# A change to a kernel

A Trainium2 kernel in raw Bass. Each change is traced through the code before it is run; then its result is given, and at the end why.

## The inputs

From the reference program:

~~~python
D_MODEL = 2048
BATCH = 1
SEQ = 256
DEPTH = 2
CHUNK = 64
N_MIXERS = 2
Q_BLOCK = 128
MLA_HEADS = 16
QK_NOPE = 128
QK_ROPE = 64
V_HEAD = 128
Q_LORA = 512
KV_LORA = 512
ROPE_THETA = 10000.0
MLA_QK = QK_NOPE + QK_ROPE
MLA_WIDTH = MLA_HEADS * V_HEAD
MLA_IN = Q_LORA + KV_LORA + QK_ROPE + MLA_WIDTH
ML_HEADS = 8
ML_QK = 128
ML_V = 256
ML_QK_WIDTH = ML_HEADS * ML_QK
ML_WIDTH = ML_HEADS * ML_V
CONV_W = 4
ML_IN = 2 * ML_QK_WIDTH + 2 * ML_WIDTH + 2 * ML_HEADS + ML_WIDTH
ALPHA = (2 * DEPTH) ** 0.25
BETA = (8 * DEPTH) ** -0.25
EPS = 1e-6
DEPTH_2 = 1
HEAD_DIM = 128
N_HEADS_A = D_MODEL // 256
N_KV_A = max(1, N_HEADS_A // 4)
N_HEADS_B = D_MODEL // 256
GRID_W = 64
NA_ROWS = 8
NA_COLS = 16
ROPE_AXIS_DIM = HEAD_DIM // 2
D_FF = -(-(8 * D_MODEL) // (3 * 256)) * 256
NORM_EPS = 1e-6
D_IN = sum(IN_SPLITS)
_drawn_inputs = setup_inputs
def setup_inputs(seed=0):
    out = dict(first_inputs(seed))
    for name, value in second_inputs(seed + 1).items():
        if name != "x":
            out[name + "_2"] = value
    return out
def setup_inputs(seed=0):
    import zlib
    import numpy as np
    out = dict(_drawn_inputs(seed))
    spreads = {}
    factors = {'mla_q_norm': 8.0,
     'mla_kv_norm': 8.0,
     'ml_conv_b': 8.0,
     'ml_head_norm': 8.0,
     'b_ada_2': 3.21,
     'norm1_w_2': 8.0,
     'q_norm_w_2': 8.0,
     'k_norm_w_2': 8.0,
     'nat_rpb_2': 8.0,
     'norm2_w_2': 3.644}
    for name, (base, spread) in spreads.items():
        noise = np.random.default_rng([zlib.crc32(name.encode()), seed]).standard_normal(out[name].shape)
        drawn = base * np.exp(spread * noise) if base else spread * noise
        out[name] = __import__('jax').numpy.asarray(drawn.astype(out[name].dtype))
    for name, factor in factors.items():
        out[name] = (out[name] * factor).astype(out[name].dtype)
    return out
~~~

## The kernel

This version passes the check below. Parts that the changes do not touch are left out, as marked.

~~~python
from contextlib import ExitStack
import concourse.bass as bass
from concourse import mybir
import numpy as np
ALU = mybir.AluOpType
ACT = mybir.ActivationFunctionType
AX_X = mybir.AxisListType.X
F32 = mybir.dt.float32
F32R = mybir.dt.float32r
I32 = mybir.dt.int32
P = 128
SEQ = 256
TOK = SEQ // P
D = 2048
KD = D // P
COLS = 1024
HALF = 512
# ... lines 18 to 20 left out
MLA_H, NOPE, ROPE, LORA = 16, 128, 64, 512
MLA_SCALE = float(NOPE + ROPE) ** -0.5
ALPHA = 4.0 ** 0.25
ML_H, ML_QK, ML_V = 8, 128, 256
# ... lines 25 to 30 left out
D_FF = 5632
KF = D_FF // P
FFN_PASSES = D_FF // HALF
PACK = {}
for _name, _n in (("q_norm", 4), ("kv_norm", 4), ("ln_w0", 16), ("ln_b0", 16), ("head_norm", 16), ("conv_w", 64),
                  ("conv_b", 16), ("norm1", 16), ("norm2", 16), ("c", 16)):
    PACK[_name] = (sum(n for _, n in PACK.values()), _n)
# ... lines 38 to 44 stand in the diff
B_Z = B_C + 16
B_QR = B_Z + 16
# ... lines 47 to 61 left out
B_FFN = B_WO + 32
B_DOWN = B_FFN + 16 * FFN_PASSES
# ... lines 64 to 88 left out
LAST_BLOCK = {"c": B_Z, "z1": B_QR, "qr": B_QN, "qn0": B_QN + 4, "qn1": B_KN, "kn0": B_KN + 4, "kn1": B_V,
              "v0": B_V + 4, "v1": B_Z0, "z0": B_MO, "mo0": B_MO + 16, "mo1": B_CONV, "mlq": B_CONV + 16,
              "mlk": B_VOZ, "lo0": B_LO + 16, "lo1": B_QA, "qa": B_KVA, "kva": B_QB, "qb": B_KB, "kb": B_VB,
              "vb": B_MERGE, "wo0": B_WO + 16, "wo1": B_FFN, "down0": B_DOWN + KF, "down1": B_DOWN + 2 * KF}
for _n, _name in enumerate(("mv0", "mv1", "mo_0", "mo_1", "mz0", "mz1")):
# ... lines 94 to 97 left out
for _p in range(FFN_PASSES):
    LAST_BLOCK[f"ffn{_p}"] = B_FFN + 16 * (_p + 1)
BANKS_BEFORE = {_name: 4 * _n for _n, _name in enumerate(
    ("cT", "x1Ta", "x1Tb", "yTa", "yTb", "hTa", "hTb", "mTa", "mTb", "h2Ta", "h2Tb"))}
TURN_COUNT = {}
# ... lines 103 to 110 stand in the diff
    ADA_BESIDE[f"ffn{_p}"] = 8
CASTS = {}
# ... lines 113 to 136 left out
def two_block_kernel(nc, positions, x, xT, pack, const, gate_b, qk_norm, rpbT, mla_w_in, mla_w_qb, mla_w_kvb,
# ... lines 138 to 141 left out
    with ExitStack() as ctx:
        def at(name, kb, shape, dt=F32):
            return nc.alloc_sbuf_tensor_at(name, shape, dt, offset=BASE + int(kb * K))
# ... lines 145 to 153 left out
        acc_g = at("acc_g", 104, [P, D])
# ... lines 155 to 164 left out
        z_tok = at("z_tok", 152, [P, TOK, D])
# ... lines 166 to 179 left out
        qkT = at("qkT", 144, [P, ML_H, 2, SEQ])
        h_tok = at("h_tok", 144, [P, ML_H, TOK, ML_V])
        mv = at("mv", 160, [P, TOK, ML_H, ML_V + 1])
        conv_tmp = at("conv_tmp", 177, [P, 8, SEQ])
# ... lines 184 to 194 stand in the diff
        ybH = at("ybH", 152, [P, N_A, SEQ], F32R)
        kbT = at("kbT", 160, [P, N_A, SEQ])
# ... lines 197 to 205 left out
        merged = sig_a
        FH = at("FH", 112, [P, KF, SEQ], F32R)
# ... lines 208 to 213 stand in the diff
        ident = at("ident", 204, [P, P])
        ones = at("ones", 204.5, [P, P])
        pk = at("pk", 205, [P, N_PACK])
        c_act = at("c_act", 206, [P, 16])
        mods = at("mods", 206.0625, [P, 2, 16])
        A_col = at("A_col", 206.1875, [P, 16])
        st = at("st", 206.25, [P, TOK, 4, 6])
# ... lines 221 to 239 left out
        sin_t = at("sin_t", 108.5, [P, TOK, 32])
        pos_i = at("pos_i", 108.75, [P, TOK], I32)
# ... lines 242 to 248 stand in the diff
        gF = at("gF", 132, [8, SEQ])
        gM = at("gM", 133, [8, SEQ])
        causal = at("causal", 134, [P, SEQ])
        G_col = at("G_col", 135, [P, TOK, ML_H])
        E_col = at("E_col", 135.0625, [P, TOK, ML_H])
# ... lines 254 to 262 left out
        ps = ctx.enter_context(nc.psum_tensor("ps", [P, 8 * HALF], F32))
# ... lines 264 to 274 left out
        ada_used = sem("ada_used")
# ... lines 276 to 279 left out
        def ev(name):
            if name not in events:
                events[name] = sem("e_" + name)
            return events[name]
# ... lines 284 to 318 left out
        def landed(n, j):
            two = max(0, min(n + 1, B_DOWN) - B_FFN)
            two = (two + RING - 1 - j) // RING if two > 0 else 0
            return 16 * (n // RING + 1 + two)
        def acc_part(u):
            vec, part = u // 4, (u % 4) * HALF
# ... lines 325 to 327 left out
        flat = "p a b -> p (a b)"
# ... lines 329 to 340 left out
        def _(sp):
            def rows(w, k):
                return w[bass.ds(k * P, P), :] if not isinstance(k, int) else w[k * P:(k + 1) * P, :]
            def stream(n0, nb, source):
                first = 0
                if n0 == 0:
                    for j in range(RING):
                        dst, src = source(j, j)
                        if j == 0:
                            sp.dma_start(dst[:, HALF:COLS], src[:, HALF:COLS]).then_inc(w_landed[j], 16)
                        else:
                            sp.dma_start(dst, src).then_inc(w_landed[j], 16)
# ... lines 353 to 355 left out
                    for j in range(RING, nb):
                        if j % RING == 0:
                            load_x(j // RING + 1)
                        dst, src = source(j, j % RING)
                        sp.wait_ge(lo_ready, j - RING + 1)
                        sp.dma_start(dst, src).then_inc(w_landed[j % RING], 16)
                    return
                with sp.Fori(first, nb // RING) as g:
                    for j in range(RING):
                        dst, src = source(RING * g + j, j)
                        sp.wait_ge(lo_ready, n0 + RING * g + j - RING + 1)
                        sp.dma_start(dst, src).then_inc(w_landed[j], 16)
# ... lines 368 to 393 left out
            def load(name, dst, src):
                sp.dma_start(dst, src).then_inc(ev(name), 16)
# ... lines 396 to 420 left out
            def cst(name):
                o, n = CONST[name]
                return const[:, o:o + n]
# ... lines 424 to 471 left out
            for c in range(2):
                for q in range(c, 2):
                    cols_ = slice(q * COLS + c * HALF, q * COLS + (c + 1) * HALF)
                    sp.wait_ge(ev(f"result{q}"), 2 + c - q)
                    sp.dma_start(out[0, P:2 * P, cols_], X[:, 1, cols_]).then_inc(ev("stored"), 16)
            sp.wait_ge(ev("stored"), 96)
        @block.gpsimd
        def _(pool):
            def load(name, dst, src):
                pool.dma_start(dst, src).then_inc(ev(name), 16)
            def cst(name, p0=0, p1=P):
                o, n = CONST[name]
                return const[p0:p1, o:o + n]
            def bcast(dst, row):
                return dst, row.partition_broadcast(P)
            def ada_units(u0, u1):
                def four(u, g, wait):
                    for j in range(RING):
                        if wait:
                            pool.wait_ge(ada_used, 16 * u + (RING * g + (j - RING + 1)))
# ... lines 492 to 508 left out
            load("pack", pk[:, :], pack)
            load("ident", ident[:, :], cst("ident"))
            load("pos", pos_i[:, :], positions)
            load("inv_freq", inv_freq[:, :], cst("inv_freq"))
            init_acc(acc_s[:, :, :].rearrange(flat), 0, 2 * D, 8)
            for half in range(2):
                load("gate_bias", gate_bias[32 * half:32 * half + 8, :], gate_b[8 * half:8 * half + 8, :])
            pool.wait_ge(block_done, 8)
            load("small1", small_raw[:, :, :],
# ... lines 518 to 522 left out
            for half in range(2):
                load("small2", small_raw[:, :, 32 * half:32 * half + 8],
                     ml_w_in[0][:, 6144 + 8 * half:6152 + 8 * half].rearrange("(k p) n -> p k n", p=P))
            init_acc(acc_g[:, :], 2 * D, D, 12)
# ... lines 527 to 532 stand in the diff
                     rpbT[:, :, 5 - half:5 - half + REL_R])
                for end, r0 in enumerate((0, PAD_ROWS + REL_C)):
                    load("padded", padded[half, r0:r0 + PAD_ROWS, :].rearrange("j c -> (j c)")
                         .rearrange("(p n) -> p n", p=32), cst("zeros", 64 * half + 32 * end, 64 * half + 32 * end + 32))
# ... lines 537 to 540 left out
            init_acc(acc_s[:, :, :].rearrange(flat), 3 * D, 2 * D, 20)
            pool.wait_ge(ev("padded"), 96)
            for qc in range(GRID_W):
                src = bass.AP(padded.tensor, padded.offset + (GRID_W - 1 - qc) * row,
                              [[(2 * GRID_W - 1) * row, 2], [1, GRID_W * row]])
                load("bias", na_bias[qc::GRID_W, :, :, :].rearrange("p c h i -> p (c h i)"), src)
            ada_units(12, 20)
            pool.wait_ge(*complete("mTa"))
            init_acc(acc_g[:, :], 5 * D, D, 24)
            ada_units(20, N_UNITS)
            pool.wait_ge(*complete("ffn10"))
            load("final_row", *bcast(final_row[:, :], final_w))
        @block.scalar
        def _(act):
# ... lines 555 to 559 left out
            def hi_block(n, j, count):
                act.wait_ge(w_landed[j], count)
                if not isinstance(n, int) or n >= RING:
                    act.wait_ge(block_done, n - RING + 1)
                nc.scalar.copy(hi[:, j, :], raw[:, j, :]).then_inc(hi_ready, 1)
# ... lines 565 to 598 left out
            def whole(name, dst, scale=1.0, width=4 * HALF):
                g = turn(name)
                src = ps[:, g:g + width]
                (nc.scalar.mul(dst, src, scale) if scale != 1.0 else nc.scalar.copy(dst, src)) \
                    .then_inc(freed_sem["act"], 1)
            def operand_part(names, part, event, gain, shift, after_second=lambda: None, after_fourth=lambda: None):
                name = names[part]
                g = grp(name)
                for k in range(8):
                    kk = 8 * part + k
# ... lines 609 to 616 left out
                    ins = nc.scalar.activation(tmp[:, (kk % 4) * SEQ:(kk % 4 + 1) * SEQ],
                                               ps[:, g + k * SEQ:g + (k + 1) * SEQ], ACT.Identity,
# ... lines 619 to 624 stand in the diff
                    nc.scalar.activation(scratch(tok, q), X[:, tok, q * COLS:(q + 1) * COLS], ACT.Square,
                                         accum_out=ss[:, 2 * q + tok:2 * q + tok + 1]).then_inc(ev("x_squares"), 1)
            def rms_tile(n, squares):
                act.wait_ge(ev("x_squares"), squares)
                act.wait_ge(ev("rms"), n)
                for q in range(2):
                    c = slice(q * COLS, (q + 1) * COLS)
                    nc.scalar.mul(h_norm[:, 0, c], X[:, 0, c], ry[:, 0:1]).then_inc(ev("h_norm0"), 1)
            def x_hi(q):
                act.wait_ge(ev(f"xT{q}"), 16)
                nc.scalar.copy(XH[:, x_part(q), :], xT_raw[:, x_part(q), :]).then_inc(ev("x_hi"), 1)
# ... lines 636 to 638 left out
            nc.scalar.copy(hi[:, 0, 0:HALF], raw[:, 0, 0:HALF]).then_inc(ev("hi0_half"), 1)
            act.wait_ge(w_landed[0], 16)
            nc.scalar.copy(hi[:, 0, HALF:COLS], raw[:, 0, HALF:COLS]).then_inc(hi_ready, 1)
# ... lines 642 to 645 left out
            def inputs_before(b):
                if b % RING == 0:
                    x_hi(b // RING + 1)
                if b == 15:
                    act.wait_ge(ev("small1"), 16)
                    nc.scalar.copy(small_parts[:, :, 0, :], small_raw[:, :, :]).then_inc(ev("small_hi"), 1)
# ... lines 652 to 664 left out
            def key_rope_before(b):
                if b == 9:
                    act.wait_ge(*complete("kr"))
                    nc.scalar.copy(krf[:, :], ps[:, grp("kr"):grp("kr") + SEQ]).then_inc(freed_sem["act"], 1)
# ... lines 669 to 709 left out
            def mla_copy(h):
# ... lines 711 to 713 left out
                nc.scalar.copy(probT[:, :], ps[:, mla_turned:mla_turned + 3 * P]).then_inc(A1["copied"], 1)
            def mla_hi(h):
                act.wait_ge(A1["backed"], h + 1)
                nc.scalar.copy(YH[:, mla_head(h), :], ps[:, mla_back:mla_back + SEQ]).then_inc(A1["hi"], 1)
# ... lines 718 to 720 left out
            for k in range(24):
# ... lines 722 to 725 left out
                if k == 7:
                    act.wait_ge(*half_of("z0"))
                    nc.scalar.copy(z_tok[:, 0, 0:COLS], T("z0", 0)).then_inc(ev("z0_freed0"), 1)
                if k == 8:
                    act.wait_ge(*complete("z0"))
                    nc.scalar.copy(z_tok[:, 1, 0:COLS], T("z0", 1)).then_inc(freed_sem["act"], 1)
# ... lines 732 to 737 left out
                if k == 9:
                    act.wait_ge(ev("z0_freed0"), 1)
                    act.wait_ge(freed_sem["act"], FREED["z0"][1])
# ... lines 741 to 761 left out
            nc.scalar.copy(mods[:, 0, :], columns("ada1a", 0)).then_inc(freed_sem["act"], 1)
# ... lines 763 to 782 left out
            turn("mlq")
            rest_blocks(B_CONV + 16, 4, 16, conv_before(0))
            act.wait_ge(ev("small2"), 32)
            nc.scalar.copy(small_parts[:, :, 0, :], small_raw[:, :, :]).then_inc(ev("small_hi"), 1)
            first4(B_VOZ)
            turn("mlk")
# ... lines 789 to 794 left out
            link(nc.scalar.activation(ge[:, :], ge[:, :], ACT.Exp))
            nc.scalar.activation(ge[:, :], ge[:, :], ACT.Ln, bias=1.0).then_inc(ev("log1p"), 1)
            v_out("mv0", 0)
# ... lines 798 to 805 stand in the diff
            first4(B_VOZ + 48)
            each_tok("mo_0", lambda t: oz[:, t, 0:COLS], ACT.Sigmoid)
            rest(B_VOZ + 48, 16)
            first4(B_VOZ + 64)
            each_tok("mo_1", lambda t: oz[:, t, COLS:], ACT.Sigmoid)
# ... lines 811 to 846 left out
            nc.scalar.mul(scale0[:, :], ident[:, :], ry[:, 0:1]).then_inc(ev("scale0"), 1)
            fourth(B_QA)
            square_root(4, 1)
            def row_copy(q):
                cols_ = slice(q * COLS, (q + 1) * COLS)
                nc.scalar.copy(X[:, 0, cols_], ps[:, row0_at(q):row0_at(q) + COLS]).then_inc(ev("row_copied"), 1)
# ... lines 853 to 862 left out
            for q in range(2):
                cols_ = slice(q * COLS, (q + 1) * COLS)
                act.wait_ge(ev("x2_rows"), 1 + q)
                nc.scalar.activation(h_norm[:, 1, cols_], X[:, 1, cols_], ACT.Square,
# ... lines 867 to 878 left out
            operand_part(("hTa", "hTb"), 1, "h_full", *modulated)
            rest_blocks(B_QA, 8, 16)
# ... lines 881 to 886 stand in the diff
            first4(B_KB)
            whole("qb", qbT[:, :, :].rearrange(flat), HD_SCALE)
            rest(B_KB, 16)
            first4(B_VB)
            whole("kb", kbT[:, :, :].rearrange(flat))
            def turned_before(b):
                if b == 11:
                    whole("g1", g_row[:, :])
                if b == 13:
                    whole("qaT", qaT[:, :, :].rearrange(flat), HD_SCALE)
                if b == 15:
                    whole("kaT", kaT[:, :, :].rearrange(flat), width=2 * SEQ)
# ... lines 899 to 902 left out
            def blk_exps(p):
# ... lines 904 to 917 left out
                if p >= 2:
# ... lines 919 to 921 left out
                    nc.scalar.copy(H[:, hh, :], ps[:, value_slot:value_slot + SEQ]).then_inc(A3["hi"], 1)
            def gate_half(name, tok, dst):
                if tok == 0:
                    act.wait_ge(*half_of(name))
                    nc.scalar.copy(dst[:, 0, :], T(name, 0)).then_inc(ev(name + "_freed0"), 1)
                else:
                    act.wait_ge(*complete(name))
                    nc.scalar.copy(dst[:, 1, :], T(name, 1)).then_inc(freed_sem["act"], 1)
# ... lines 930 to 986 left out
            def ffn_hi(p):
                act.wait_ge(ev("ffn_turned"), p + 1)
                g = grp(f"ffn{p}")
                nc.scalar.copy(FH[:, 4 * p:4 * p + 4, :].rearrange(flat), ps[:, g:g + COLS]) \
# ... lines 991 to 994 left out
            for p in range(FFN_PASSES):
                n0 = B_FFN + 16 * (p + 1)
                first4(n0)
# ... lines 998 to 1003 stand in the diff
                    rest(n0, 16, g0=2)
            whole("g2", g2_row[:, :])
# ... lines 1006 to 1014 left out
            def result(tok, cols_):
                nc.scalar.mul(X[:, tok, cols_], X[:, tok, cols_], ry[:, tok:tok + 1]).then_inc(ev("result0"), 1)
# ... lines 1017 to 1033 left out
        def _(dve):
# ... lines 1035 to 1047 left out
            def ada_block(u, k):
# ... lines 1049 to 1052 left out
                else:
                    dve.wait_ge(ada_used, m)
                dve.wait_ge(ada_landed[m % RING], 16 * (m // RING + 1))
                nc.vector.scalar_tensor_tensor(out=acc, in0=ada_raw[:, m % RING, :], scalar=c_act[:, k:k + 1], in1=acc,
                                               op0=ALU.mult, op1=ALU.add).then_inc(ada_used, 1)
# ... lines 1058 to 1070 left out
            def rest_blocks(n0, b0, b1, nb, name=None, hooks=(), before=lambda b: None, beside=None):
                name, start = beside or (name, 0)
                nb -= start
                count = ADA_BESIDE.get(name, 0)
# ... lines 1075 to 1183 left out
            def split_operand(part, event, n0, first_lo=False):
                for k, n in ((0, 1), (1, 1), (2, 2), (4, 2), (6, 2)) if part == 0 else ((k, 2) for k in range(8, 16, 2)):
# ... lines 1186 to 1191 left out
                    nc.vector.tensor_tensor(l, src, h.bitcast(F32), ALU.subtract).then_inc(tile_split, 1)
                    if first_lo and k == 0:
                        lo_block(n0, 0)
            nc.vector.memset(ones[:, :], 1.0).then_inc(ev("ones"), 1)
            def x_lo(q):
                dve.wait_ge(ev("x_hi"), q + 1)
                nc.vector.tensor_tensor(XL[:, x_part(q), :], xT_raw[:, x_part(q), :],
                                        XH[:, x_part(q), :].bitcast(F32), ALU.subtract).then_inc(ev("x_lo"), 1)
            x_lo(0)
            dve.wait_ge(ev("hi0_half"), 1)
            nc.vector.tensor_tensor(lo[:, 0, 0:HALF], raw[:, 0, 0:HALF], hi[:, 0, 0:HALF].bitcast(F32),
                                    ALU.subtract).then_inc(ev("lo0_half"), 1)
            dve.wait_ge(hi_ready, 1)
            nc.vector.tensor_tensor(lo[:, 0, HALF:COLS], raw[:, 0, HALF:COLS], hi[:, 0, HALF:COLS].bitcast(F32),
                                    ALU.subtract).then_inc(lo_ready, 1)
# ... lines 1207 to 1244 left out
            def key_lo():
                dve.wait_ge(ev("small_hi"), 1)
                nc.vector.tensor_tensor(small_parts[:, :, 1, :], small_raw[:, :, :],
                                        small_parts[:, :, 0, :].bitcast(F32), ALU.subtract).then_inc(ev("small_lo"), 1)
            def fold_table():
                dve.wait_ge(ev("ident"), 16)
# ... lines 1251 to 1330 left out
            def mla_gated(h):
                after(inverse[h])
                dve.wait_ge(A1["summed"], h + 1)
                if h == 0:
                    dve.wait_ge(freed_sem["act"], FREED["z1"][1])
# ... lines 1336 to 1347 left out
            def mla_lo(h):
                dve.wait_ge(A1["hi"], h + 1)
                hd = mla_head(h)
                nc.vector.tensor_tensor(YL[:, hd, :], ps[:, mla_back:mla_back + SEQ], YH[:, hd, :].bitcast(F32),
                                        ALU.subtract).then_inc(A1["lo"], 1)
# ... lines 1353 to 1456 left out
            nc.vector.tensor_tensor(small_parts[:, :, 1, 0:40], small_raw[:, :, 0:40],
                                    small_parts[:, :, 0, 0:40].bitcast(F32), ALU.subtract).then_inc(ev("small_lo"), 1)
            first4(B_VOZ)
            turn("mlk")
            for tok in range(TOK):
                mark(nc.vector.memset(mv[:, tok, :, ML_V:ML_V + 1], 1.0))
            rest_blocks(B_VOZ, 4, 16, 16, "mv0", before=conv_before(1))
# ... lines 1464 to 1470 left out
            link(nc.vector.tensor_scalar(ge[:, :], gf[:, :], -1.0, None, ALU.mult))
            nc.vector.tensor_tensor(ge[:, :], ge[:, :], gf[:, :], ALU.min).then_inc(ev("neg_abs"), 1)
# ... lines 1473 to 1475 left out
            link(nc.vector.scalar_tensor_tensor(out=gf[:, :], in0=gf[:, :], scalar=0.0, in1=ge[:, :], op0=ALU.min,
                                                op1=ALU.subtract))
            link(nc.vector.tensor_tensor_scan(gF[:, :], gM[:, :], gf[:, :], 0.0, ALU.mult, ALU.add))
            link(nc.vector.tensor_tensor(gi[:, :], gi[:, :], gF[:, :], ALU.subtract))
# ... lines 1480 to 1493 stand in the diff
            first4(B_VOZ + 64)
            def gate_z(name, q):
# ... lines 1496 to 1502 left out
            def decay_argument(h):
                b = 4 * HALF
                if h == 0:
                    dve.wait_ge(M2["prep"], 1)
                    mark(nc.vector.tensor_copy(G_col[:, :, :].rearrange(flat), ps[:, 6 * HALF:6 * HALF + 16]))
                    nc.vector.tensor_copy(E_col[:, :, :].rearrange(flat), ps[:, 6 * HALF + 16:6 * HALF + 32]) \
# ... lines 1509 to 1569 left out
            def split_y(name, k0, ks):
                for k in ks:
# ... lines 1572 to 1576 left out
                    nc.vector.scalar_tensor_tensor(out=XL[:, k0 + k, :], in0=ps[:, o:o + SEQ],
                                                   scalar=col("head_norm", k0 + k),
                                                   in1=XH[:, k0 + k, :].bitcast(F32), op0=ALU.mult, op1=ALU.subtract) \
# ... lines 1580 to 1585 left out
            rest_blocks(B_LO, 4, 6, 16, "lo0")
            gate_z("mz1", 1)
            norm_factors(8)
            rest_blocks(B_LO, 6, 7, 16, "lo0")
            gated(8, 8)
            rest_blocks(B_LO, 7, 9, 16, "lo0")
            split_y("yTb", 8, range(4))
            rest_blocks(B_LO, 9, 10, 16, "lo0")
            split_y("yTb", 8, range(4, 8))
# ... lines 1595 to 1600 stand in the diff
                    mark(nc.vector.tensor_copy(mods[:, 0, :], columns(name, 0)))
                o = PACK[norm][0]
                free(nc.vector.scalar_tensor_tensor(out=A_col[:, :], in0=columns(name, int(shift)), scalar=1.0,
                                                    in1=pk[:, o:o + 16], op0=ALU.add, op1=ALU.mult))
            rest_blocks(B_LO + 16, 7, 16, 16, "lo1")
            def rms_token(tok, n_squares, src, by_sqrt=False):
                dve.wait_ge(ev("x_squares"), n_squares)
                if src is None:
                    src = ss[:, 4 + tok:5 + tok]
                    link(nc.vector.tensor_tensor(src, ss[:, tok:tok + 1], ss[:, 2 + tok:3 + tok], ALU.add))
                if by_sqrt:
                    root_start(1.0 / D, src, tok)
                else:
                    rsqrt(1, 1.0 / D, src, ev("rms"), at=tok)
            def normalise_second(halves):
                for half in halves:
                    cols_ = slice(half * COLS, (half + 1) * COLS)
                    nc.vector.tensor_scalar(h_norm[:, 1, cols_], X[:, 1, cols_], ry[:, 1:2], None, ALU.mult) \
# ... lines 1619 to 1627 left out
            def x2_rows(tok):
                for q in range(2):
                    cols_ = slice(q * COLS, (q + 1) * COLS)
                    dve.wait_ge(ev(f"x2_weighted{tok}"), q + 1)
                    nc.vector.scalar_tensor_tensor(out=X[:, tok, cols_], in0=X[:, tok, cols_],
                                                   scalar=ry[:, tok:tok + 1], in1=row_b[:, cols_], op0=ALU.mult,
                                                   op1=ALU.add).then_inc(ev("x2_rows"), 1)
            last_residual("lo1", 0)
            dve.wait_ge(ev("rows1"), 64)
            x2_weighted(0, 3, "row_root")
            last_residual("lo1", 1)
# ... lines 1639 to 1650 left out
            rest_blocks(B_QA, 4, 8, 16)
            split_operand(1, "h_full", B_QA)
# ... lines 1653 to 1658 stand in the diff
                def squares():
                    link(nc.vector.tensor_tensor(sq, x, x, ALU.mult))
                    link(nc.vector.tensor_reduce(ss[:, 0:heads], sq, AX_X, ALU.add))
                def scale():
                    rsqrt(heads, 1.0 / HD, ss[:, 0:heads])
                    link(nc.vector.tensor_tensor(x, x, ry[:, 0:heads].unsqueeze(2).broadcast_to([P, heads, HD]),
                                                 ALU.mult))
                def gain():
                    link(nc.vector.tensor_tensor(x, x, qkn[:, which, :].unsqueeze(1).broadcast_to([P, heads, HD]),
# ... lines 1668 to 1670 left out
            def rope_heads(x, heads, tok, event):
                v = x.rearrange("p h (i two) -> p h i two", two=2)
# ... lines 1673 to 1677 left out
                c, s = (tab[:, tok, :].unsqueeze(1).broadcast_to([P, heads, HD // 2]) for tab in (cos2, sin2))
# ... lines 1679 to 1735 left out
            def blk_lo(h):
                H, L, hh = blk_head(h)
                dve.wait_ge(A3["hi"], h + 1)
                nc.vector.tensor_tensor(L[:, hh, :], ps[:, value_slot:value_slot + SEQ],
                                        H[:, hh, :].bitcast(F32), ALU.subtract).then_inc(A3["lo"], 1)
# ... lines 1741 to 1825 left out
            dve.wait_ge(freed_sem["act"], FREED["g1"][1])
# ... lines 1827 to 1845 left out
            def ffn_lo(p):
                g = grp(f"ffn{p}")
                dve.wait_ge(ev("ffn_hi"), p + 1)
                nc.vector.tensor_tensor(FL[:, 4 * p:4 * p + 4, :].rearrange(flat), ps[:, g:g + COLS],
                                        FH[:, 4 * p:4 * p + 4, :].rearrange(flat).bitcast(F32),
                                        ALU.subtract).then_inc(product_done, 1)
# ... lines 1852 to 1854 left out
            for p in range(FFN_PASSES):
                n0 = B_FFN + 16 * (p + 1)
                nb = 16 if p < FFN_PASSES - 1 else KF
                first4(n0)
# ... lines 1859 to 1864 stand in the diff
                    rest(n0, nb, g0=2)
            first4(B_DOWN + KF)
            dve.wait_ge(freed_sem["act"], FREED["g2"][1])
# ... lines 1868 to 1880 left out
            def last_quarter(c):
                dve.wait_ge(*(complete("down1") if c else three_of("down1")))
                cols_ = slice(COLS + c * HALF, COLS + (c + 1) * HALF)
# ... lines 1884 to 1886 left out
                nc.vector.tensor_tensor(X[:, 1, cols_], X[:, 1, cols_], t, ALU.add).then_inc(ev("x4"), 1)
# ... lines 1888 to 1896 left out
            for c in range(2):
                cols_ = slice(COLS + c * HALF, COLS + (c + 1) * HALF)
# ... lines 1899 to 1902 left out
        def _(pe):
            mm = nc.tensor.matmul
# ... lines 1905 to 1988 left out
            def small_linear(name, n, count):
                g = start(name)
                pe.wait_ge(ev("small_lo"), count)
# ... lines 1992 to 2025 left out
            def first_block(g, b):
                for c in range(2):
                    for w, xs in ((hi, (XH, XL)), (lo, (XH,))):
                        if b == 0 and c == 0:
                            pe.wait_ge(ev("hi0_half" if w is hi else "lo0_half"), 1)
                        else:
                            pe.wait_ge(hi_ready if w is hi else lo_ready, b + 1)
                        for x in xs:
                            pe.wait_ge(ev("x_hi" if x is XH else "x_lo"), 1)
# ... lines 2035 to 2040 left out
            pe.wait_ge(ev("ones"), 1)
# ... lines 2042 to 2073 left out
            def mla_scores(h):
# ... lines 2075 to 2080 left out
                for blk, (o, nk) in enumerate(MLA_UNITS):
                    t = slice(blk * P, (blk + 1) * P)
                    dst = ps[:, mla_score + o:mla_score + o + nk]
                    mm(dst, qT[:, hd, t], kT[:, hd, 0:nk], start=(blk == 0), stop=False, skip_group_check=True)
                    ins = mm(dst, qrT[:, hd // 2, t], krT[:, hd % 2, 0:nk], start=False, stop=True,
                             skip_group_check=True)
# ... lines 2087 to 2132 left out
            def out_part(b, tok):
# ... lines 2134 to 2138 left out
                if b == 0 and tok == 1:
                    pe.wait_ge(freed_sem["act"], FREED["z0"][1])
# ... lines 2141 to 2167 left out
            def ada_columns(name, vecs, units):
                g = start(name)
                pe.wait_ge(ada_used, 16 * units)
# ... lines 2171 to 2181 left out
            unread(grp("mlq"), 1)
            turn_first("x1Ta", X, x1_ready, first_token)
            turn_first("x1Ta", X, x1_ready, second_token)
            unread(grp("mlq"), 2)
            x1_tiles = chunks_ready("x1Ta")
            feature_major("mlq", B_CONV, 16, XH, XL, x1_tiles, blocks=(0, 5), hi_first=True)
# ... lines 2188 to 2190 left out
            feature_major("mlq", B_CONV, 16, XH, XL, x1_tiles, blocks=(5, 16))
            feature_major("mlk", B_CONV + 16, 16, XH, XL)
            token_major("mv0", B_VOZ, 16, XH, XL, then=lambda b: small_linear("gates", 40, 2) if b == 13 else None)
            for n, name in enumerate(("mv1", "mo_0", "mo_1")):
                token_major(name, B_VOZ + 16 * (n + 1), 16, XH, XL)
            def prepare_heads():
                pe.wait_ge(freed_sem["act"], FREED["mo_1"][1])
                pe.wait_ge(ev("exp_m"), 1)
                for n, src in enumerate((gi, gF)):
                    for tok in range(TOK):
# ... lines 2201 to 2213 stand in the diff
                b = 5 * HALF
                kk, qq = qkT[:, h, 1, :], qkT[:, h, 0, :]
                mm(ps[:, b:b + SEQ], kk[:, 0:P], qq, start=True, stop=True, skip_group_check=True)
                mm(ps[:, b + SEQ:b + SEQ + P], kk[:, P:SEQ], qq[:, P:SEQ], start=True, stop=True,
                   skip_group_check=True).then_inc(M2["st"], 1)
            def head_values(h):
                pe.wait_ge(M2["w"], h + 1)
                d = decay[:, h % 2, :]
                for tok in range(TOK):
# ... lines 2223 to 2228 left out
                    for n, (w, s) in enumerate(parts):
                        ins = mm(ps[:, b:b + ML_V + 1], w, mv[:, s, h, :], start=(n == 0),
# ... lines 2231 to 2237 stand in the diff
                    head_values(b // 4)
                    if b // 4 + 1 < ML_H:
                        head_scores(b // 4 + 1)
            token_major("mz0", B_VOZ + 64, 16, XH, XL, then=heads_after)
            token_major("mz1", B_VOZ + 80, 16, XH, XL, then=lambda b: heads_after(16 + b),
                        first_free=(ev("mz0_first"), 1))
            pe.wait_ge(M2["w"], ML_H)
# ... lines 2245 to 2247 left out
            token_major("lo0", B_LO, 16, XH, XL, y_tiles, blocks=(0, 1), first_free=(ev("mz1_first"), 1))
            transposes("yTa", operand_tiles(oz, 0)[8:], {0: (M2["h"], 15), 4: (M2["h"], 16)})
            token_major("lo0", B_LO, 16, XH, XL, y_tiles, blocks=(1, 7))
            pe.wait_ge(M2["y"], 16)
# ... lines 2252 to 2263 stand in the diff
            for n in range(4):
                if n == 0:
                    pe.wait_ge(ev("x2_weighted0"), 1)
                if n == 2:
                    pe.wait_ge(freed_sem["dve"], FREED["lo1"][1])
                o = row0_at(n // 2) + n % 2 * HALF
                mm(ps[:, o:o + HALF], ident[:, :], row_b[:, n * HALF:(n + 1) * HALF], start=True, stop=False,
                   skip_group_check=True)
            for n in range(4):
# ... lines 2273 to 2276 left out
                ins = mm(ps[:, o:o + HALF], scale0[:, :], X[:, 0, n * HALF:(n + 1) * HALF], start=False, stop=True,
                         skip_group_check=True)
# ... lines 2279 to 2292 left out
            token_major("kva", B_KVA, 8, XH, XL, per_block=2)
            feature_major("qb", B_QB, 16, XH, XL)
# ... lines 2295 to 2301 stand in the diff
                                       for tok in range(TOK)])
                if b == 11:
# ... lines 2304 to 2307 left out
            def blk_head_step(p):
                if p == 0:
                    pe.wait_ge(freed_sem["act"], FREED["vb"][1])
                if p < 2 * N_A:
                    if p:
                        pe.wait_ge(A3["exped"], 2 * p)
                    for i in (2 * p, 2 * p + 1):
                        h, t = p % N_A, slice(i % 2 * P, (i % 2 + 1) * P)
                        q, k = (qbT[:, h, t], kbT[:, h, :]) if p < N_A else (qaT[:, h, t], kaT[:, h // (N_A // N_KV), :])
                        o = score_slot(i)
                        mm(ps[:, o:o + SEQ], q, k, start=True, stop=True, skip_group_check=True) \
                            .then_inc(A3["scored"], 1)
                if 2 <= p:
# ... lines 2321 to 2325 left out
                    for t in range(TOK):
                        v = vb_tok[:, t, h * HD:(h + 1) * HD] if h < N_A \
                            else kva_tok[:, t, N_KV + (h - N_A) // (N_A // N_KV), :]
                        ins = mm(ps[:, o:o + SEQ], v, probT2[:, t, :], start=(t == 0), stop=(t == TOK - 1),
                                 skip_group_check=True)
# ... lines 2331 to 2388 left out
            def turn_product(p):
                pe.wait_ge(ev("ffn_product"), p + 1)
                g = grp(f"ffn{p}")
                for f in range(4):
                    for tok in range(TOK):
                        o = g + f * SEQ + tok * P
                        ins = nc.tensor.transpose(ps[:, o:o + P], tmp[:, tok * HALF + f * P:tok * HALF + (f + 1) * P],
                                                  ident[:, :])
# ... lines 2397 to 2405 left out
            for p in range(1, FFN_PASSES):
                token_major(f"ffn{p}", B_FFN + 16 * p, 16, XH, XL, then=product_before(p))
            def down0_after(b):
# ... lines 2409 to 2415 stand in the diff
    c = np.zeros((P, N_CONST), np.float32)
    def put(name, value, rows=P):
        o, n = CONST[name]
        c[:rows, o:o + n] = np.asarray(value, np.float32).reshape(rows, n)
    put("ident", np.eye(P))
    put("inv_freq", np.tile(10000.0 ** (-np.arange(0, ROPE, 2) / ROPE), (P, 1)))
    p, t = np.arange(P)[:, None], np.arange(SEQ)[None]
    put("causal", np.where(p <= t, 0.0, NEG))
    qc, kc = (np.arange(P) % GRID_W)[:, None], np.arange(GRID_W)[None]
    start = np.clip(qc - NA_COLS // 2, 0, GRID_W - NA_COLS)
    put("window", np.where((kc >= start) & (kc < start + NA_COLS), 0.0, NEG))
    inv = (np.float32(10000.0) ** (-np.arange(0, HD // 2, 2, dtype=np.float32) / (HD // 2))).astype(np.float32)
    tok = np.arange(SEQ)
    ang = np.concatenate([(tok // GRID_W).astype(np.float32)[:, None] * inv,
# ... lines 2430 to 2435 stand in the diff
    import concourse.bacc as _bacc
    from concourse.bass_utils import run_bass_kernel_spmd as _run
    i = {n: np.asarray(a) for n, a in inputs.items()}
# ... lines 2439 to 2444 left out
    args = {
        "positions": i["positions"].reshape(TOK, P).T, "x": i["x"], "xT": i["x"][0].T,
        "pack": np.concatenate([pack[n] for n in PACK], axis=1), "const": shape_constants(),
        "gate_b": i["ml_gate_b"].reshape(2 * ML_H, 1),
        "qk_norm": np.concatenate([i["q_norm_w_2"], i["k_norm_w_2"]], axis=0),
# ... lines 2450 to 2468 left out
~~~

## The check

Each version is built for the chip and then run in the instruction-level simulator with its race detector on. The run must end, and the outputs must be finite and agree with the reference within bounds. A version can fail by a data race, a semaphore race, a deadlock, NaN or inf, wrong values, a read of memory that it has not written, or a refusal by the build. The simulator fills memory that was never written with NaN and refuses most reads of bytes that still belong to an earlier tile.

## Change 1, to the kernel above

~~~diff
--- before.py
+++ after.py
@@ -38,7 +38,7 @@
 N_PACK = sum(n for _, n in PACK.values())
 CONST = {}
 for _name, _n in (("ident", 128), ("inv_freq", 32), ("causal", 256), ("window", 64), ("zeros", PAD_ROWS * N_A * REL_R // 32),
-                  ("cos", 128), ("sin", 128)):
+                  ("cos", 128), ("sin", 128), ("select", 1024)):
     CONST[_name] = (sum(n for _, n in CONST.values()), _n)
 N_CONST = sum(n for _, n in CONST.values())
 B_C = 0
@@ -103,8 +103,8 @@
 for _name in GROUP:
     if _name not in LAST_BLOCK and _name not in BANKS_BEFORE:
         TURN_COUNT[_name] = len(TURN_COUNT) + 1
-ADA_BESIDE = {"z1": 16, "kv": 12, "z0": 16, "mo0": 16, "mo1": 14, "mlq": 0, "mlk": 4, "mv0": 16, "mv1": 20, "mo_0": 20,
-              "mo_1": 20, "mz0": 6, "mz1": 6, "lo0": 8, "lo1": 10,
+ADA_BESIDE = {"z1": 20, "kv": 12, "z0": 16, "mo0": 16, "mo1": 14, "mlq": 0, "mlk": 4, "mv0": 16, "mv1": 17, "mo_0": 17,
+              "mo_1": 18, "mz0": 8, "mz1": 8, "lo0": 8, "lo1": 10,
               "qa": 8, "kb": 12, "vb": 16, "ga0": 12, "ga1": 12, "gb0": 12, "gb1": 16, "oa0": 6, "ob0": 6, "oa1": 6,
               "ob1": 6, "wo0": 12, "wo1": 12}
 for _p in range(1, 9):
@@ -184,11 +184,13 @@
         oz = at("oz", 176.5, [P, TOK, D])
         z_tmp = at("z_tmp", 136, [P, TOK, COLS])
         decay = at("decay", 192.5, [P, 2, 384])
-        select = at("select", 195.5, [P, ML_H, P], F32R)
+        select = at("select", 195.5, [8, ML_H, P])
         h_norm = at("h_norm", 160, [P, TOK, D])
         qa_tok = at("qa_tok", 128, [P, TOK, N_A, HD])
         yaL = at("yaL", 128, [P, N_A, SEQ], F32R)
         g_row = at("g_row", 136, [P, D])
+        gate1_hi = at("gate1_hi", 136, [P, D], F32R)
+        gate_lo = at("gate_lo", 104, [P, D], F32R)
         qaT = at("qaT", 144, [P, N_A, SEQ])
         yaH = at("yaH", 144, [P, N_A, SEQ], F32R)
         qbT = at("qbT", 152, [P, N_A, SEQ])
@@ -208,6 +210,7 @@
         FL = at("FL", 156, [P, KF, SEQ], F32R)
         xsq = at("xsq", 64, [P, 2 * TOK, COLS])
         g2_row = at("g2_row", 96, [P, D])
+        gate2_hi = at("gate2_hi", 96, [P, D], F32R)
         final_row = at("final_row", 56, [P, D])
         last_x = at("last_x", 48, [P, COLS])
         tmp = at("tmp", 200, [P, COLS])
@@ -242,7 +245,6 @@
         pos_f = at("pos_f", 108.78125, [P, TOK])
         inv_freq = at("inv_freq", 108.8125, [P, 32])
         gate_bias = at("gate_bias", 207.375, [64, 1])
-        ge_parts = at("ge_parts", 128, [P, SEQ], F32R)
         gi = at("gi", 129, [8, SEQ])
         gf = at("gf", 130, [8, SEQ])
         ge = at("ge", 131, [8, SEQ])
@@ -527,6 +529,7 @@
             ada_units(5, 6)
             pool.wait_ge(*complete("gates"))
             load("causal", causal[:, :], cst("causal"))
+            load("select", select[:, :, :].rearrange(flat), cst("select", 0, 8))
             row = N_A * REL_R
             for half in range(2):
                 load("padded", padded[half, PAD_ROWS:PAD_ROWS + REL_C, :].rearrange("j (h i) -> j h i", h=N_A),
@@ -619,6 +622,11 @@
                                                scale=gain(kk), bias=shift(kk))
                     if kk % 2 or kk == 0:
                         ins.then_inc(ev(event), 1)
+            def gate_hi(dst, units):
+                act.wait_ge(ada_used, 16 * units)
+                for q in range(2):
+                    cols_ = slice(q * COLS, (q + 1) * COLS)
+                    nc.scalar.copy(dst[:, cols_], acc_g[:, cols_]).then_inc(ev("gate_hi"), 1)
             def half_squares(q, event, scratch, toks=range(TOK)):
                 for tok in toks:
                     act.wait_ge(ev(event), 2 * q + tok + 1)
@@ -798,8 +806,6 @@
             rest(B_VOZ + 16, 16)
             act.wait_ge(ev("stabiliser"), 1)
             nc.scalar.activation(gF[:, :], gF[:, :], ACT.Exp, scale=-1.0).then_inc(ev("exp_m"), 1)
-            act.wait_ge(ev("ge_zero"), 1)
-            nc.scalar.copy(ge_parts[0:8, :], ge[:, :]).then_inc(ev("ge_hi"), 1)
             first4(B_VOZ + 32)
             v_out("mv1", 1)
             rest(B_VOZ + 32, 16)
@@ -881,6 +887,7 @@
             first4(B_KVA)
             each_tok("qa", lambda t: qa_tok[:, t].rearrange(flat))
             rest(B_KVA, 8)
+            gate_hi(gate1_hi, 12)
             first4(B_QB)
             each_tok("kva", lambda t: kva_tok[:, t].rearrange(flat), width=HALF)
             rest(B_QB, 16)
@@ -998,6 +1005,8 @@
                 ffn_silu(p)
                 rest_blocks(n0, 4, 8)
                 ffn_hi(p)
+                if p == FFN_PASSES - 2:
+                    gate_hi(gate2_hi, 24)
                 if p < FFN_PASSES - 1:
                     rest_blocks(n0, 8, 16)
                 else:
@@ -1480,14 +1489,8 @@
             link(nc.vector.tensor_tensor_scan(gM[:, :], gi[:, :], gi[:, :], 0.0, ALU.max, ALU.max))
             mark(nc.vector.tensor_scalar(ge[:, :], gM[:, :], -1.0, None, ALU.mult))
             nc.vector.tensor_tensor(gF[:, :], gF[:, :], gM[:, :], ALU.add).then_inc(ev("stabiliser"), 1)
-            nc.vector.memset(ge_parts[:, :].bitcast(F32), 0.0).then_inc(ev("ge_zero"), 1)
             rest(B_VOZ + 16, 16, "mv1")
             first4(B_VOZ + 32)
-            dve.wait_ge(ev("ge_hi"), 1)
-            nc.vector.tensor_tensor(ge_parts[32:40, :], ge[:, :], ge_parts[0:8, :].bitcast(F32), ALU.subtract) \
-              .then_inc(ev("heads_ready"), 1)
-            one, two = (ident[:, o:o + ML_H].unsqueeze(2).broadcast_to([P, ML_H, P]) for o in (0, 32))
-            nc.vector.tensor_tensor(select[:, :, :], one, two, ALU.add).then_inc(ev("heads_ready"), 1)
             rest(B_VOZ + 32, 16, "mo_0")
             first4(B_VOZ + 48)
             rest(B_VOZ + 48, 16, "mo_1")
@@ -1595,6 +1598,12 @@
             rest_blocks(B_LO, 10, 16, 16, "lo0")
             first4(B_LO + 16)
             residual("lo0", 0, [lambda b=b: rest_blocks(B_LO + 16, b, b + 1, 16, "lo1") for b in (4, 5, 6)])
+            def gate_split(src, n):
+                for q in range(2):
+                    cols_ = slice(q * COLS, (q + 1) * COLS)
+                    dve.wait_ge(ev("gate_hi"), 2 * n - 1 + q)
+                    nc.vector.tensor_tensor(gate_lo[:, cols_], acc_g[:, cols_], src[:, cols_].bitcast(F32),
+                                            ALU.subtract).then_inc(ev("gate_lo"), 1)
             def modulation(name, norm, shift):
                 turn(name)
                 if shift:
@@ -1653,6 +1662,7 @@
             rest_blocks(B_QA, 8, 16, 16, beside=("qa", 4))
             first4(B_KVA)
             rest(B_KVA, 8, "kva")
+            gate_split(gate1_hi, 1)
             first4(B_QB)
             def norm_heads(x, heads, which):
                 sq = tmp[:, 0:heads * HD].rearrange("p (h e) -> p h e", e=HD)
@@ -1859,6 +1869,8 @@
                 ffn_product(p)
                 rest_blocks(n0, 4, 8, nb, f"ffn{p + 1}")
                 ffn_lo(p)
+                if p == FFN_PASSES - 2:
+                    gate_split(gate2_hi, 2)
                 if p < 8:
                     rest_blocks(n0, 8, 16, 16, f"ffn{p + 1}")
                 else:
@@ -2201,13 +2213,13 @@
                         o = 6 * HALF + 16 * n + 8 * tok
                         ins = nc.tensor.transpose(ps[:, o:o + 8], src[:, tok * P:(tok + 1) * P], ident[0:8, 0:8])
                 ins.then_inc(M2["prep"], 1)
-                pe.wait_ge(ev("heads_ready"), 2)
+                pe.wait_ge(ev("select"), 16)
                 pe.wait_ge(ev("qk"), 16)
             def head_scores(h):
                 if h >= 1:
                     pe.wait_ge(M2["arg"], h)
                 b = 4 * HALF
-                mm(ps[:, b:b + SEQ], select[:, h, :], ge_parts[:, :], start=True, stop=True,
+                mm(ps[:, b:b + SEQ], select[:, h, :], ge[:, :], start=True, stop=True,
                    skip_group_check=True).then_inc(M2["bc"], 1)
                 if h >= 1:
                     pe.wait_ge(M2["w"], h)
@@ -2231,7 +2243,7 @@
                                  stop=(n == len(parts) - 1), skip_group_check=True)
                     ins.then_inc(M2["pv"], 1)
             def heads_after(b):
-                if b == 1:
+                if b == 0:
                     prepare_heads()
                     head_scores(0)
                 if b % 4 == 3:
@@ -2252,12 +2264,14 @@
             transposes("yTb", operand_tiles(oz, 8))
             token_major("lo0", B_LO, 16, XH, XL, y_tiles, blocks=(7, 16))
             token_major("lo1", B_LO + 16, 16, XH, XL, half_done=True)
-            def ada_row(name, units):
+            def ada_row(name, src, count):
                 g = start(name)
-                pe.wait_ge(ada_used, 16 * units)
+                pe.wait_ge(ev("gate_lo"), count)
                 for n in range(4):
-                    ins = mm(ps[:, g + n * HALF:g + (n + 1) * HALF], ones[:, :], acc_g[:, n * HALF:(n + 1) * HALF],
-                             start=True, stop=True, skip_group_check=True)
+                    for part in (src, gate_lo):
+                        ins = mm(ps[:, g + n * HALF:g + (n + 1) * HALF], ones[:, :].bitcast(F32R),
+                                 part[:, n * HALF:(n + 1) * HALF], start=part is src, stop=part is gate_lo,
+                                 skip_group_check=True)
                 done(ins)
             h_ready = [(ev("h_norm0"), 1), (ev("h_norm1"), 1)]
             pe.wait_ge(ev("rows1"), 64)
@@ -2295,7 +2309,7 @@
             feature_major("kb", B_KB, 16, XH, XL)
             def vb_after(b):
                 if b == 6:
-                    ada_row("g1", 12)
+                    ada_row("g1", gate1_hi, 2)
                 if b == 9:
                     pe.wait_ge(ev("qk_roped"), 2)
                     transposes("qaT", [(h * SEQ + tok * P, qa_tok[:, tok, h, :]) for h in range(N_A)
@@ -2409,7 +2423,7 @@
                 if b == 5:
                     turn_product(FFN_PASSES - 1)
                 if b == 12:
-                    ada_row("g2", 24)
+                    ada_row("g2", gate2_hi, 4)
             token_major("down0", B_DOWN, KF, FH, FL, lambda k: (product_done, k // 4 + 1), then=down0_after)
             token_major("down1", B_DOWN + KF, KF, FH, FL, half_done="quarters")
 def shape_constants():
@@ -2430,6 +2444,7 @@
                           (tok % GRID_W).astype(np.float32)[:, None] * inv], axis=1).astype(np.float64)
     for name, f in (("cos", np.cos), ("sin", np.sin)):
         put(name, f(ang).reshape(TOK, P, HD // 2).transpose(1, 0, 2))
+    put("select", np.repeat(np.eye(8), P, axis=1), 8)
     return c
 _OUTS = [((1, SEQ, D), "float32")]
 def kernel(**inputs):
~~~

### Trace

1. The hunks in order.
- `CONST` gains `select`, 1024 columns; `shape_constants` fills rows 0 to 7.
- `ADA_BESIDE`: z1, mv1, mo_0, mo_1, mz0, mz1 change.
- `select` becomes `[8, ML_H, P]` F32 at 195.5.
- New F32R tensors: `gate1_hi` (136, on `g_row`), `gate_lo` (104, on `acc_g`), `gate2_hi` (96, on `g2_row`).
- `ge_parts`, `ge_zero`, `ge_hi`, `heads_ready` go.
- Pool loads `select`, event `select`.
- ACT gains `gate_hi`, called with 12 and 24 units.
- DVE gains `gate_split`, events `gate_hi`, `gate_lo`.
- PE: `prepare_heads` waits on `select` and moves to `b == 0`; `head_scores` reads `ge`; `ada_row` does two matmuls per bank with `ones.bitcast(F32R)`.

2. Unit counts. Old changed entries: 16+20+20+20+6+6 = 88. New: 20+17+17+18+8+8 = 88. The total is kept. Cumulative new counts: z1 20, kv 32, z0 48, mo0 64, mo1 78, mlk 82, mv0 98, mv1 115, mo_0 132, mo_1 150, mz0 158, mz1 166, lo0 174, lo1 184, qa 192. The old counts were 16, 28, 44, 60, 74, 78, 94, 114, 134, 154, 160, 166. Up to mv1 the blocks run at most 4 earlier; from mz1 on they match.
Does an earlier block meet a pool gate? Blocks 80 to 95 (`ada_units(5, 6)`) are issued before `complete("gates")`; block 96 onward after it. Now blocks 96 and 97 fall inside mv0, where `gates` is issued after `b == 13`. With 16 beside 12 weight blocks, these two are the last of mv0, near weight blocks 14 and 15. PE needs only `lo` of block 13 to reach `small_linear("gates")`. The placement lines (1075 onward) are left out, so no cycle is shown. Block 128, the first into `acc_g`, follows `init_acc(acc_g...)`, which comes earlier on the pool than `select`.

3. Is `gate_hi(gate1_hi, 12)` reachable? It waits `ada_used >= 192`. DVE reaches 192 at the end of `rest_blocks(B_QA, 8, 16, 16, beside=("qa", 4))`, which needs ACT's `hi` blocks of qa, issued before, and the DMAs behind `ada_landed`. DVE's `gate_split(…, 1)` waits `gate_hi` 1 then 2 after `rest(B_KVA, 8)`; ACT issues both copies after its own `rest(B_KVA, 8)`. No cycle.
Second use: after 192 come kb 12, vb 16, ga0 to gb1 52, four o-passes 24, wo 24, ffn1 to ffn8 64: 192 + 192 = 384 = 16·24. DVE finishes ffn8's share in pass p = 7; ACT waits at p = 9. The count agrees. `gate_split(…, 2)` waits 3 and 4, PE waits `gate_lo` 2 and 4.

4. In-place subtraction. `gate_lo` and `acc_g` both sit at 104, 8 KiB each. For q = 0, DVE overwrites columns 0 to 1023 after `gate_hi >= 1`, the ACT copy of those same columns; ACT's second copy reads columns 1024 onward, disjoint. `ada_used >= 192` covers DVE's last accumulation through ACT's wait. Input and output share one address element for element, all partitions from 0. Ordered.

5. Reuse of 104. `init_acc(acc_g[:, :], 5 * D, D, 24)` follows `pool.wait_ge(*complete("mTa"))`, a PE group after `g1`, whose matmuls read `gate_lo`; the Trainium skill's TensorE page states that matmuls complete in program order. `init_acc` rewrites the bytes under the name `acc_g` before ACT reads them again. The second `gate_lo` write follows `gate_hi >= 3`, which follows unit 24.

6. Who used 136 to 144 before `gate1_hi`? `z_tmp` at 136 in the mz0/mz1 phase, long finished along the PE chain to the qa pass. `qa_tok` is 128 to 136, `qaT` starts at 144; neither overlaps. Tensors on lines 197 to 205 are left out. `whole("g1", g_row)` overwrites 136 after `turn("g1")`, so after PE has read `gate1_hi`.
For 96 to 104: `gate2_hi` is written at pass 9 of the FFN. `xsq` is 64 to 80, `FH` begins at 112. Other tenants of 96 are left out. `whole("g2", g2_row)` comes after the group's turn.

7. `select`. 8·128·4 = 4096 bytes, 195.5 to 199.5, after `decay` (192.5 + 3 = 195.5) and before `tmp` at 200. It is now written by DMA after `complete("gates")`, earlier than the old DVE write. `oz` ends at 192.5 and `conv_tmp` at 185; no printed tensor overlaps. PE waits 16 on its own event. The source is `[8, 1024]`, matching the destination. `select[k, h, :]` is 1 for k = h, so the matmul broadcasts `ge[h, :]` to 128 partitions, in F32 with both operands on partitions 0 to 7.

8. Removed waits: is PE's read of `ge` still ordered? DVE writes `mark(tensor_scalar(ge, gM, -1.0))`, then `tensor_tensor(gF…).then_inc(stabiliser)`. ACT waits `stabiliser`, increments `exp_m`; PE waits `exp_m` in `prepare_heads`. The `stabiliser` increment belongs to the later instruction on the same in-order DVE queue. The old reader, ACT's copy into `ge_parts`, leaned on increments of later DVE instructions in the same way, and the skill's warning concerns back-to-back same-engine reads, not this three-engine chain. The `ge` write is ordered only through the DVE queue, with `mark`'s body left out; no race is shown.

9. `b == 0`. `prepare_heads` waits `FREED["mo_1"]`, given by ACT's `each_tok("mo_1")` after `first4(B_VOZ + 64)`; those four `hi` blocks need `block_done` of mo_1 blocks only. `qk` was produced beside earlier passes. No cycle, and banks 4 and 6 are freed by that wait.

10. Operand legality in `ada_row`. `ones = at("ones", 204.5, [P, P])` is F32, and its printed writer is `nc.vector.memset(ones[:, :], 1.0)`, an F32 write. The new matmul consumes it as F32R through `.bitcast(F32R)`. These printed F32R operands of the passing kernel are written as F32R by their producers: `YH`, `FH` by ACT copies, `YL`, `FL` by DVE subtractions, `small_parts` by both, and the old `select` by a `tensor_tensor` into an F32R tensor, built that way even though it held only 0 and 1. The printed bitcasts to F32 are reads, with one exception: `memset(ge_parts[:, :].bitcast(F32), 0.0)` wrote F32 into an F32R tensor that a matmul then read on all 128 partitions, and that built. So a memset as producer of an F32R operand was accepted. Here the direction differs: the tensor is declared F32 and the view is cast. The Trainium skill does not say whether the build refuses this; its DMA page only notes that F32R is a distinct destination type. The value 1.0 is exact either way. Both operands are F32R, output 512 columns, one bank, `start` on the first part and `stop` on the second.

11. Forecast. No printed line gives a certain fault. The remaining risks rank as: the F32 `ones` viewed as F32R at build, the read of `ge` by PE, the tenants of 136 and 96 KiB, and blocks 96 and 97 beside mv0. The riskiest new access is DVE's in-place write of `gate_lo` over `acc_g`, closed by `dve.wait_ge(ev("gate_hi"), 2 * n - 1 + q)`. The version is expected to pass, with a build refusal the likeliest alternative.

Verdict before the run: it passes the check (chance of passing: 62 in 100).

### Result

The version passed the check. It also gave the right result on a Trainium2 chip.

## Why change 1 passed

A near version read memory that it had not written, or went out of bounds:

~~~text
RuntimeError: Attempt to read data for sbuf tensor ones_r_122 (id: 79) accessed memory that's potentially conflicting with
  - ones_121 (line 144, 
~~~

From that version to this one:

~~~diff
--- before.py
+++ after.py
@@ -217,5 +217,4 @@
         ident = at("ident", 204, [P, P])
         ones = at("ones", 204.5, [P, P])
-        ones_r = at("ones_r", 204.5, [P, P], F32R)
         pk = at("pk", 205, [P, N_PACK])
         c_act = at("c_act", 206, [P, 16])
@@ -2271,5 +2270,5 @@
                 for n in range(4):
                     for part in (src, gate_lo):
-                        ins = mm(ps[:, g + n * HALF:g + (n + 1) * HALF], ones_r[:, :],
+                        ins = mm(ps[:, g + n * HALF:g + (n + 1) * HALF], ones[:, :].bitcast(F32R),
                                  part[:, n * HALF:(n + 1) * HALF], start=part is src, stop=part is gate_lo,
                                  skip_group_check=True)
~~~

The weakest place was the new F32R operand in `ada_row`. The 512 bytes per partition at 204.5 have one printed writer, `nc.vector.memset(ones[:, :], 1.0).then_inc(ev("ones"), 1)`, which writes them under the name `ones`; PE waits `pe.wait_ge(ev("ones"), 1)` earlier in its stream than `ada_row`. The line `ones[:, :].bitcast(F32R)` reads those bytes through the same tensor that wrote them, changing only the view.

The near version declared `ones_r = at("ones_r", 204.5, [P, P], F32R)` and gave `ones_r[:, :]` to the matmul. No instruction writes under that name, so the bytes still belonged to `ones`, and the message names that pair: a read of `ones_r_122` conflicting with `ones_121`. The deciding rule comes from the message and the check's description: most reads of bytes that still belong to another tensor are refused. No chip run of the near version is shown; the bytes would likely have held 1.0.

The other aliases keep the rule. `gate1_hi`, `gate2_hi` and `gate_lo` are each written under their own names before PE reads them, with `gate_lo` following `dve.wait_ge(ev("gate_hi"), 2 * n - 1 + q)`, and `init_acc` rewrites 104 as `acc_g`.

The trace in hindsight. Step 10 decided it: it found the memset as the writer of `ones` and left only the build's acceptance open. It did not say that reading under the writer's own name is what keeps the read clean. Step 7 is false where it says that no printed tensor overlaps `select`: `FL` at 156 holds 44·256·4 bytes, 44 KiB, so it runs to 200 and covers 195.5 to 199.5. Its printed writer is `ffn_lo`, in the FFN passes after the heads, and the run reported no fault there. Step 2 overstates in saying that PE needs only `lo` of block 13: `small_linear` also waits `pe.wait_ge(ev("small_lo"), count)`, which DVE gives before `first4(B_VOZ)`. The build and chip run settle the `.bitcast(F32R)` doubt; the simulator run shows no deadlock for blocks 96 and 97, and no reported race on `ge` or at 136 and 96. Steps 2, 3, 6, 8 and 9 rested on left-out lines: the placement inside `rest_blocks`, other tenants, the body of `mark`, and "banks 4 and 6 are freed by that wait".

To carry over. When a change needs existing SBUF bytes in another dtype in a kernel with hand-placed offsets, check that the reader uses the tensor that wrote them, through a bitcast, or that the new name at that offset gets its own write before the first read.
